# A change to a kernel

A Trainium2 kernel in Tile for eight cores. Each change is traced through the code before it is run; then its result is given, and at the end why.

## The inputs

From the reference program:

~~~python
D_MODEL = 1024
BATCH = 1
SEQ = 512
DEPTH = 2
HEAD_DIM = 64
N_HEADS = D_MODEL // HEAD_DIM
ATTN_DIM = N_HEADS * HEAD_DIM
D_FF = 256 * ((8 * D_MODEL // 3 + 255) // 256)
ROPE_THETA = 10000.0
RMS_EPS = 1e-6
N_A_LAYERS = DEPTH // 2
N_B_LAYERS = DEPTH - N_A_LAYERS
MOBA_BLOCK = 256
MOBA_TOPK = 3
MOBA_Q_CHUNK = 16
DILATED_BRANCHES = ((128, 1), (512, 4), (2048, 16))
N_BRANCHES = len(DILATED_BRANCHES)
N_SUBLAYERS = 3
kernel_name = "yoco_moba_longnet_macaron_adaln"
_drawn_inputs = setup_float32
def setup_float32(seed: int = 0) -> dict:
    key = jax.random.key(0)
    ks = jax.random.split(key, 17)
    D, F = D_MODEL, D_FF
    def w(k, shape, fan_in, gain=1.0):
        return jax.random.normal(k, shape, jnp.float32) * (gain * fan_in ** -0.5)
    def norm_gain(k, shape):
        return 1.0 + 0.05 * jax.random.normal(k, shape, jnp.float32)
    return {
        "x": jax.random.normal(ks[0], (BATCH, SEQ, D), jnp.float32),
        "c": jax.random.normal(ks[1], (BATCH, D), jnp.float32),
        "ada_w": w(ks[2], (DEPTH, D, N_SUBLAYERS * 3 * D), D, 0.5),
        "ada_b": 0.02 * jax.random.normal(ks[3], (DEPTH, N_SUBLAYERS * 3 * D), jnp.float32),
        "norm_g": norm_gain(ks[4], (DEPTH, N_SUBLAYERS, D)),
        "ffn_w_gate": w(ks[5], (DEPTH, 2, D, F), D),
        "ffn_w_up": w(ks[6], (DEPTH, 2, D, F), D),
        "ffn_w_down": w(ks[7], (DEPTH, 2, F, D), F),
        "moba_w_qkv": w(ks[8], (N_A_LAYERS, D, 3 * ATTN_DIM), D),
        "moba_w_o": w(ks[9], (N_A_LAYERS, ATTN_DIM, D), ATTN_DIM),
        "kv_ada_w": w(ks[10], (D, 2 * D), D, 0.5),
        "kv_ada_b": 0.02 * jax.random.normal(ks[11], (2 * D,), jnp.float32),
        "kv_norm_g": norm_gain(ks[12], (D,)),
        "kv_w": w(ks[13], (D, N_BRANCHES * 2 * ATTN_DIM), D),
        "dil_w_q": w(ks[14], (N_B_LAYERS, D, N_BRANCHES * ATTN_DIM), D),
        "dil_w_o": w(ks[15], (N_B_LAYERS, ATTN_DIM, D), ATTN_DIM),
        "final_g": norm_gain(ks[16], (D,)),
    }
def setup_float32(seed=0):
    import zlib
    import numpy as np
    out = dict(_drawn_inputs(seed))
    spreads = {}
    factors = {'ada_b': 2.789, 'norm_g': 3.48, 'kv_ada_b': 8.0, 'kv_norm_g': 8.0}
    for name, (base, spread) in spreads.items():
        noise = np.random.default_rng([zlib.crc32(name.encode()), seed]).standard_normal(out[name].shape)
        drawn = base * np.exp(spread * noise) if base else spread * noise
        out[name] = __import__('jax').numpy.asarray(drawn.astype(out[name].dtype))
    for name, factor in factors.items():
        out[name] = (out[name] * factor).astype(out[name].dtype)
    return out
def setup_inputs():
    return {k: jnp.asarray(v).astype(jnp.bfloat16) for k, v in setup_float32(0).items()}
~~~

## The kernel

This version passes the check below. Parts that the changes do not touch are left out, as marked.

~~~python
import numpy as np
import ml_dtypes
import concourse.bass as bass
from concourse import mybir
BF = mybir.dt.bfloat16
HF = mybir.dt.float16
F32 = mybir.dt.float32
I32 = mybir.dt.int32
ALU = mybir.AluOpType
ACTF = mybir.ActivationFunctionType
AX = mybir.AxisListType
GROUPS = [list(range(8))]
S, D, F = 512, 1024, 2816
FS = F // 8
KD = D // 128
NCH = 2
T = S // NCH
TL = T // 8
FT = [(0, 128), (128, 128), (256, 96)]
NEG = -1e30
EPS = 1e-6
SH = ("core_a", "core_b", "hbm")
DIL = (1, 4, 16)
def input_shard_spec():
    return {
        "c": (None, SH),
        "ada_w": (None, SH, None),
        "kv_ada_w": (SH, None),
# ... lines 29 to 52 left out
    ang = np.arange(512, dtype=np.float64)[None, :] * inv[np.arange(128) % 32][:, None]
    sign = np.where(np.arange(128) % 64 < 32, -1.0, 1.0)[:, None]
    rope = np.concatenate([np.cos(ang), np.sin(ang) * sign], axis=1)
    return (small.astype(ml_dtypes.bfloat16), masks.astype(ml_dtypes.bfloat16),
            rope.astype(np.float32))
class Mixer:
    def __init__(self):
        self.now = 0.0
        self.sides = []
    def spawn(self, gen, delay=0.0):
        side = [self.now + delay, gen, None]
        self.sides.append(side)
        return side
    def _step(self, side):
        try:
            dt = next(side[1])
            side[0] = max(side[0], self.now) + dt
        except StopIteration as e:
            side[2] = (e.value,)
            self.sides.remove(side)
    def _advance(self):
        while True:
            due = [s for s in self.sides if s[0] <= self.now]
            if not due:
                return
            self._step(min(due, key=lambda s: s[0]))
    def main(self, gen):
        while True:
            try:
                dt = next(gen)
            except StopIteration as e:
                return e.value
            self.now += dt
            self._advance()
    def join(self, side):
        while side[2] is None:
            self.now = max(self.now, side[0])
            self._advance()
        return side[2][0]
def kernel(tc, ins, outs):
    nc = tc.nc
    out = outs[0]
    small_np, masks_np, rope_np = _tables()
    small_d = nc.inline_tensor(small_np, name="tab_small")
    masks_d = nc.inline_tensor(masks_np, name="tab_masks")
    rope_d = nc.inline_tensor(rope_np, name="tab_rope")
    with (
        tc.sbuf_pool(name="const", bufs=1) as cp,
        tc.sbuf_pool(name="work", bufs=2) as wp,
        tc.psum_pool(name="psum", bufs=1) as pp,
        tc.manual_schedule(),
    ):
        mx = Mixer()
        pid = nc.sync.partition_id()
        pid_a = nc.scalar.partition_id()
        BUFS = {"mm": 4, "at": 2, "o": 1, "bd": 1}
        def mm_ps(tag="mm"):
            return pp.tile([128, 512], F32, name=tag, tag=tag, bufs=BUFS[tag])
        chain = []
        def load(dst, src, depth=2):
            ins_ = nc.sync.dma_start(dst, src)
# ... lines 114 to 140 stand in the diff
            u = cp.tile([128, KD, FS], BF, name="wu", tag="wu", bufs=2)
            dn = cp.tile([128, 3, D], BF, name="wd", tag="wd", bufs=2)
# ... lines 143 to 148 stand in the diff
            wg[l, s], wu[l, s], wd[l, s] = g, u, dn
        load_ffn(0, 0, 8)
        load_ada((0, 1), ins["ada_w"][0, :, 3 * D:6 * D], 3 * D, load)
        load_ada((0, 2), ins["ada_w"][0, :, 6 * D:], 3 * D, load)
        wqkv = cp.tile([128, KD, 3, 128], BF, name="wqkv")
        for j in range(3):
            load(wqkv[:, :, j, :], ins["moba_w_qkv"][0, :, bass.ds(pid * 128 + j * D, 128)].rearrange("(k p) f -> p k f", p=128))
        rope = cp.tile([128, 2 * S], F32, name="rope")
        load(rope[:], rope_d[:, :])
        cos, sin = rope[:, 0:S], rope[:, S:2 * S]
        masks = cp.tile([128, 2176], BF, name="masks")
        load(masks[:], masks_d[:, :])
        m_causal, m_b1, m_b2 = masks[:, 0:512], masks[:, 512:1024], masks[:, 1024:1536]
        m_b0, m_t0, m_t01, m_m2 = masks[:, 1536:1792], masks[:, 1792:1920], masks[:, 1792:2048], masks[:, 2048:2176]
        wo = [cp.tile([128, D], BF, name=f"wo{i}") for i in range(2)]
        load(wo[0][:], ins["moba_w_o"][0, :, :])
# ... lines 165 to 174 stand in the diff
        wq = cp.tile([128, KD, 3, 128], BF, name="wq")
# ... lines 176 to 181 stand in the diff
        sel = cp.tile([128, 2], HF, name="sel")
        nc.vector.memset(sel[:], 0.0)
        nc.vector.memset(sel[0:1, 0:1], 1.0)
        nc.vector.memset(sel[64:65, 1:2], 1.0)
        stat = [cp.tile([128, 128], HF, name=f"stat{i}") for i in range(4)]
        for i in range(4):
            nc.vector.memset(stat[i][:], 0.0)
        def qk_pads(name, n):
            q = [cp.tile([128, n, S], HF, name=f"{name}q{h}") for h in range(2)]
# ... lines 191 to 208 stand in the diff
        nc.scalar.activation(cth[:], c_sb[:], ACTF.Tanh, scale=0.5)
        chalf = cp.tile([128, 1], F32, name="chalf")
        nc.vector.tensor_scalar(chalf[:], c_sb[:], 0.5, None, ALU.mult)
        csil = cp.tile([128, 1], F32, name="csil")
        nc.vector.scalar_tensor_tensor(csil[:], cth[:], 1.0, chalf[:], ALU.add, ALU.mult)
# ... lines 214 to 240 stand in the diff
            nc.vector.tensor_reduce(part[:], ps[:, 0:2 * nb].rearrange("p (b e) -> p b e", e=2), AX.X, ALU.add)
            every = cp.tile([128, 8, nb], F32, name="me", tag="me", bufs=1)
            with tc.collective(replica_groups=GROUPS, shared_outs=[every[:]], sems=1, stream="mod") as cc:
                (recv,) = cc.sems
                inc = cc.remote_dma_broadcast_einops(every[:], part[:], remote_sem=recv, repeat="R p f -> S p R f")
                cc.wait_inc(recv, inc, acquire=[every[:]])
            yield 3.0
            m = cp.tile([128, nb], F32, name=f"mod_{name}")
# ... lines 249 to 286 stand in the diff
            return y
        def send_h(c, xn, shift, dst):
            hs = f_tile("hs", HF, 4)
            nc.vector.tensor_add(hs[:], xn[:], bc_t(shift))
            with tc.collective(replica_groups=GROUPS, shared_outs=[dst], sems=1, stream=f"c{c}") as cc:
                (recv,) = cc.sems
                inc = cc.remote_dma_broadcast_einops(dst, hs[:], remote_sem=recv, repeat="R p k t -> S p R k t")
                cc.wait_inc(recv, inc, acquire=[dst])
        def h_tile():
            return wp.tile([128, 8, KD, TL], HF, name="h", tag="h", bufs=3)
        def y_tile():
            return wp.tile([128, 8, KD, TL], HF, name="ys", tag="ys", bufs=2)
        def boundary(c, ys, targets):
            rv = wp.tile([128, 8, KD * TL], HF, name="rv", tag="rv", bufs=2)
            with tc.collective(replica_groups=GROUPS, shared_outs=[rv[:]], sems=1, stream=f"c{c}") as cc:
                (recv,) = cc.sems
                inc = cc.remote_dma_broadcast_einops(rv[:], ys[:].rearrange("p s k t -> p s (k t)"), remote_sem=recv, rearrange="R p S f -> S p R f")
                cc.wait_inc(recv, inc, acquire=[rv[:]])
            yield 3.2
# ... lines 306 to 319 stand in the diff
            yield 0.7
            res = []
# ... lines 322 to 332 stand in the diff
                    dst = dst[:]
                send_h(c, xn, mods[key][1], dst)
                yield 0.9
            return res[0]
        evac_n = [0]
        def evac_scaled(dst, src, scale):
            evac_n[0] += 1
            if evac_n[0] % 2:
                nc.scalar.activation(dst, src, ACTF.Copy, scale=scale)
# ... lines 342 to 348 stand in the diff
                for k in range(KD):
                    nc.tensor.matmul(psg[0:fn, 0:T], g[:, k, f0:f0 + fn], h[:, :, k, :], start=(k == 0), stop=(k == KD - 1))
                th = wp.tile([128, T], F32, name="th", tag="th")
                nc.scalar.activation(th[0:fn, :], psg[0:fn, 0:T], ACTF.Tanh, scale=0.5)
                t2 = wp.tile([128, T], F32, name="t2", tag="t2")
                nc.vector.scalar_tensor_tensor(t2[0:fn, :], th[0:fn, :], 1.0, psg[0:fn, 0:T], ALU.add, ALU.mult)
                yield 1.05
                for k in range(KD):
                    nc.tensor.matmul(psu[0:fn, 0:T], u[:, k, f0:f0 + fn], h[:, :, k, :], start=(k == 0), stop=(k == KD - 1))
                nc.vector.tensor_mul(hid[0:fn, ft, :], t2[0:fn, :], psu[0:fn, 0:T])
# ... lines 359 to 370 stand in the diff
                    for ft in range(2):
# ... lines 372 to 380 stand in the diff
                ps2 = mm_ps()
                nc.tensor.matmul(ps2[:, 0:n], swap, qs[:], start=True, stop=True)
                for b in range(0, n, 256):
                    t1 = wp.tile([128, 256], F32, name="rt1", tag="rt1")
                    nc.vector.tensor_mul(t1[:], ps[:, b:b + 256], cos[:, t0 + b:t0 + b + 256])
                    t2 = wp.tile([128, 256], F32, name="rt2", tag="rt2")
                    nc.vector.tensor_mul(t2[:], ps2[:, b:b + 256], sin[:, t0 + b:t0 + b + 256])
                    for h in range(2):
                        r = slice(64 * h, 64 * h + 64)
                        nc.vector.tensor_add(dst[h][r, gi, t0 + b:t0 + b + 256], t1[r, :], t2[r, :])
            late = None
            for rhs_k, w, n, t0, dst, gi in jobs:
                ps = mm_ps()
                for k in range(KD):
                    nc.tensor.matmul(ps[:, 0:n], w(k), rhs_k(k), start=(k == 0), stop=(k == KD - 1))
                    if n > 256 and k == KD // 2:
                        yield 1.05
                qs = wp.tile([128, n], HF, name="qs", tag="qs")
                nc.scalar.copy(qs[:], ps[:, 0:n])
                if late:
                    tail(*late)
                yield 1.2
                late = (ps, qs, n, t0, dst, gi)
            yield from ()
            return lambda: tail(*late)
        def evac_v(ps, v, gi, ti, nt):
            pv = ps[:, 0:nt * 128].rearrange("p (a f) -> p a f", f=128)
            nc.vector.tensor_copy(v[0][:, gi, ti:ti + nt, 0:64], pv[:, :, 0:64])
            nc.scalar.copy(v[1][:, gi, ti:ti + nt, 64:128], pv[:, :, 64:128])
        def by_token(hc, h, c):
            nc.vector.tensor_copy(hc[:, :, c * T:(c + 1) * T].rearrange("p k (r t) -> p r k t", r=8), h)
        def qkv(c, h, hc):
            nt = T // 128
            late = yield from proj_rope([(lambda k: h[:, :, k, :], lambda k, j=j: wqkv[:, k, j, :], T, c * T, pads, 0) for j, pads in ((0, mq), (1, mk))])
            by_token(hc, h[:], c)
            late()
            psv = mm_ps()
            for ti in range(nt):
                t0 = c * T + ti * 128
                for k in range(KD):
                    nc.tensor.matmul(psv[:, ti * 128:(ti + 1) * 128], hc[:, k, t0:t0 + 128], wqkv[:, k, 2, :], start=(k == 0), stop=(k == KD - 1))
                yield 0.6
            evac_v(psv, mv, 0, c * nt, nt)
        def max_rows(acc, i0, q, n, at):
            ps = mm_ps(at)
            for i in range(2):
                st = stat[i0 + i]
                nc.vector.tensor_scalar(st[:, 64:65], acc[:, 2 * i:2 * i + 1], -1.0 / 64.0, None, ALU.mult)
                nc.vector.tensor_scalar(st[:, 0:1], acc[:, 2 * i + 1:2 * i + 2], -1.0 / 64.0, None, ALU.mult)
            yield 0.5
            for i in range(2):
                nc.tensor.matmul(ps[:, i * 128:(i + 1) * 128], stat[i0 + i][:], ident, start=True, stop=True)
            for h in range(2):
                r = slice(64, 65) if h == 0 else slice(0, 1)
                src = ps[r, 0:256].unsqueeze(1).to_broadcast([1, n, 256])
                nc.scalar.copy(q[h][r, :, i0 * 128:(i0 + 2) * 128], src)
            yield 0.9
        def finish_o(po):
            l = wp.tile([128, T], HF, name="l", tag="l")
            nc.scalar.copy(l[0:64, :], po[64:128, 0:T])
            nc.scalar.copy(l[64:128, :], po[0:64, T:2 * T])
            yield 0.7
            nt = T // 128
            pc = mm_ps("at")
            for i in range(nt):
                nc.tensor.matmul(pc[:, 2 * i:2 * i + 2], l[:, i * 128:(i + 1) * 128], sel[:], start=True, stop=True)
            lc = wp.tile([128, 2 * nt], F32, name="lc", tag="lc")
            nc.vector.reciprocal(lc[:], pc[:, 0:2 * nt])
            lb = wp.tile([128, 2 * nt, 64], HF, name="lb", tag="lb")
            nc.vector.tensor_copy(lb[:], lc[:].unsqueeze(2).to_broadcast([128, 2 * nt, 64]))
            yield 0.9
            pb = mm_ps("at")
            for i in range(nt):
                nc.tensor.matmul(pb[:, i * 128:(i + 1) * 128], lb[:, 2 * i:2 * i + 2, :].rearrange("p h f -> p (h f)"), ident, start=True, stop=True)
            li = wp.tile([128, T], F32, name="li", tag="li")
            nc.scalar.copy(li[:], pb[:, 0:T])
            yield 0.6
            oT = wp.tile([128, T], HF, name="oT", tag="oT")
            nc.vector.tensor_mul(oT[0:64, :], po[0:64, 0:T], li[0:64, :])
# ... lines 460 to 472 stand in the diff
            nc.vector.tensor_tensor_reduce(junk[:, 0:n], ps, mask, 1.0, -3e38, ALU.add, ALU.max, acc)
        def pass2(items, at, po, behind=2):
            late = []
            for scores, n, pv in items:
                ps = mm_ps(at)
                scores(ps)
                p = wp.tile([128, T], HF, name="pT", tag="pT", bufs=4)
                nc.scalar.activation(p[:, 0:n], ps[:, 0:n], ACTF.Exp, scale=0.125)
                late.append((pv, p))
                if len(late) > behind:
                    f, a = late.pop(0)
                    f(a)
                yield 0.4
            for f, a in late:
                f(a)
                yield 0.3
        def mm(*a, start, stop):
            nc.tensor.matmul(*a, start=start, stop=stop, skip_group_check=True)
        def moba_attn(c, at):
            q, k, v = mpads
            q0 = c * T
            tiles = range(q0 // 128, (q0 + T) // 128)
            acc = wp.tile([128, 4], F32, name="acc", tag="acc", bufs=2)
            for ii, i in enumerate(tiles):
                n = (i + 1) * 128
                for h in range(2):
                    ps = mm_ps(at)
                    nc.tensor.matmul(ps[:, 0:n], q[h][:, 0, i * 128:(i + 1) * 128], k[h][:, 0, 0:n], start=True, stop=True)
                    max_pass(ps[:, 0:n], n, m_causal[:, 512 - n:512], acc[:, 2 * ii + h:2 * ii + h + 1])
                    yield 0.3 * (i + 1) / 2
            yield 0.6
            yield from max_rows(acc, tiles[0], q, 1, at)
            po = mm_ps("o")
            items = []
            last = tiles[-1]
            for h in range(2):
                for j in range(last + 1):
                    qa, n = max(j * 128, q0), q0 + T - max(j * 128, q0)
                    diag = j * 128 >= q0
                    def scores(ps, h=h, j=j, qa=qa, n=n, diag=diag):
                        mm(ps[:, 0:n], k[h][:, 0, j * 128:(j + 1) * 128], q[h][:, 0, qa:qa + n], start=True, stop=not diag)
                        if diag:
                            mm(ps[:, 0:128], ident, m_t0, start=False, stop=True)
                    def pv(p, h=h, j=j, qa=qa, n=n):
                        mm(po[:, h * T + qa - q0:(h + 1) * T], v[h][:, 0, j, :], p[:, 0:n], start=(j == 0), stop=(j == last))
                    items.append((scores, n, pv))
            yield from pass2(items, at, po)
            return (yield from finish_o(po))
        def dil_attn(c, at):
            q, k, v = dpads
            q0 = c * T
            tiles = range(q0 // 128, (q0 + T) // 128)
            acc = wp.tile([128, 12], F32, name="acc6", tag="acc6", bufs=2)
            for ii, i in enumerate(tiles):
                for h in range(2):
                    for g in range(3):
                        k0 = max(0, (i - 1) * 128) if g == 0 else 0
                        n = (i + 1) * 128 - k0
                        mask = (m_b0[:, 256 - n:256], m_b1[:, 512 - n:512], m_b2[:, 512 - n:512])[g]
                        ps = mm_ps(at)
                        nc.tensor.matmul(ps[:, 0:n], q[h][:, g, i * 128:(i + 1) * 128], k[h][:, g, k0:k0 + n], start=True, stop=True)
# ... lines 534 to 537 left out
            mx4 = wp.tile([128, 4], F32, name="mx4", tag="mx4", bufs=2)
            nc.vector.tensor_reduce(mx4[:], acc[:].rearrange("p (a g) -> p a g", g=3), AX.X, ALU.max)
            yield from max_rows(mx4, tiles[0], q, 3, at)
            po = mm_ps("o")
            items = []
            first, last = tiles[0], tiles[-1]
            nq = T // 4
            for h in range(2):
                oh = po[:, h * T:(h + 1) * T]
                for j in [first] + [j for j in range(max(0, first - 1), last + 1) if j != first]:
                    qa, qb = max(j * 128, q0), min((j + 2) * 128, q0 + T)
                    def scores(ps, h=h, j=j, qa=qa, qb=qb):
                        n = qb - qa
                        mm(ps[:, 0:n], k[h][:, 0, j * 128:(j + 1) * 128], q[h][:, 0, qa:qb], start=True, stop=False)
                        mm(ps[:, 0:n], ident, m_t01[:, qa - j * 128:qb - j * 128], start=False, stop=True)
                    def pv(p, h=h, j=j, qa=qa, qb=qb, oh=oh):
                        mm(oh[:, qa - q0:qb - q0], v[h][:, 0, j, :], p[:, 0:qb - qa], start=(j == first), stop=False)
                    items.append((scores, qb - qa, pv))
                for g, mask in ((1, m_t0), (2, m_m2)):
                    def scores(ps, h=h, g=g, mask=mask):
                        k4 = k[h][:, g, :].rearrange("p (i x) -> p x i", x=4)
                        q4 = q[h][:, g, q0:q0 + T].rearrange("p (i x) -> p x i", x=4)
                        mm(ps[:, 0:T], ident, mask[:, q0 // 4:q0 // 4 + nq].unsqueeze(1).to_broadcast([128, 4, nq]), start=True, stop=False)
                        for r in range(4):
                            mm(ps[:, r * nq:(r + 1) * nq], k4[:, r, :], q4[:, r, :], start=False, stop=(r == 3))
                    def pv(p, h=h, g=g, oh=oh):
                        o4 = oh.rearrange("p (i x) -> p x i", x=4)
                        for r in range(4):
                            mm(o4[:, r, :], v[h][:, g, r, :], p[:, r * nq:(r + 1) * nq], start=False, stop=(g == 2 and r == 3))
                    items.append((scores, T, pv))
            yield from pass2(items, at, po)
            return (yield from finish_o(po))
        def kv_proj(hc):
            hk = hkv[:].rearrange("p c r k t -> p (c r) k t")
            late = yield from proj_rope([(lambda k: hk[:, :, k, :], lambda k, g=g: wkv[:, k, 2 * g, :], S, 0, dk, g) for g in range(3)])
            for c in range(NCH):
                by_token(hc, hkv[:, c], c)
            for g in range(3):
                psv = mm_ps()
                for ti in range(4):
                    for k in range(KD):
                        lhs = hc[:, k, ti * 128:(ti + 1) * 128] if g == 0 else hc[:, k, ti::4]
                        nc.tensor.matmul(psv[:, ti * 128:(ti + 1) * 128], lhs, wkv[:, k, 2 * g + 1, :], start=(k == 0), stop=(k == KD - 1))
                    if g == 0 and ti == 0:
                        late()
                    yield 0.53
                evac_v(psv, dv, g, 0, 4)
        def q_proj(c, h):
            late = yield from proj_rope([(lambda k: h[:, :, k, :], lambda k, g=g: wq[:, k, g, :], T, c * T, dq, g) for g in range(3)])
            late()
        def final(c, of):
            ps = mm_ps()
            for k in range(KD):
                j, e = k // 2, k % 2
                nc.tensor.matmul(ps[32 * j:32 * j + TL, e * 128:(e + 1) * 128], of[:, k, :], ident, start=True, stop=True, skip_group_check=True)
            orow = wp.tile([128, 256], BF, name="orow", tag="orow")
            nc.vector.tensor_copy(orow[:], ps[:, 0:256])
            oall = wp.tile([128, 8, 256], BF, name="oall", tag="rv", bufs=2)
            with tc.collective(replica_groups=GROUPS, shared_outs=[oall[:]], sems=1, stream=f"c{c}") as cc:
                (recv,) = cc.sems
                inc = cc.remote_dma_broadcast_einops(oall[:], orow[:], remote_sem=recv, repeat="R p f -> S p R f")
                cc.wait_inc(recv, inc, acquire=[oall[:]])
            for j in range(4):
                nc.sync.dma_start(out[0, c * T:(c + 1) * T, j * 256:(j + 1) * 256].rearrange("(r t) d -> t r d", t=TL), oall[32 * j:32 * j + TL])
# ... lines 602 to 635 stand in the diff
        hc = wp.tile([128, KD, S], HF, name="hc", tag="hc", bufs=1)
# ... lines 637 to 652 stand in the diff
        mx.join(m1)
        b0 = mx.spawn(boundary(0, ys, [((1, 0), None), ("kv", hkv[:, 0])]))
        ys = mx.main(ffn(0, 1, 1, mx.join(b1)))
        b1 = mx.spawn(boundary(1, ys, [((1, 0), None), ("kv", hkv[:, 1])]))
        ys = mx.main(ffn(1, 0, 0, mx.join(b0)))
        b0 = mx.spawn(boundary(0, ys, [((1, 1), None)]))
        ys = mx.main(ffn(1, 0, 1, mx.join(b1)))
        b1 = mx.spawn(boundary(1, ys, [((1, 1), None)]))
        hc = wp.tile([128, KD, S], HF, name="hc", tag="hc", bufs=1)
        mx.main(kv_proj(hc))
# ... lines 663 to 672 stand in the diff
        ys = mx.main(ffn(1, 1, 1, mx.join(b1)))
        final(0, mx.join(b0))
        b1 = mx.spawn(boundary(1, ys, [(None, None)]))
        final(1, mx.join(b1))
~~~

## The check

Each version is built for the chip and then run in the instruction-level simulator with its race detector on. The run must end, and the outputs must be finite and agree with the reference within bounds. A version can fail by a data race, a semaphore race, a deadlock, NaN or inf, wrong values, a read of memory that it has not written, or a refusal by the build. The simulator fills memory that was never written with NaN and refuses most reads of bytes that still belong to an earlier tile. Tile gives a tile its slot at its first write; tiles of one tag take their slots in the order in which the code first writes them, while other ready work may be reordered; a deadlock over slots is found when the kernel is built.

## Change 1, to the kernel above

~~~diff
--- before.py
+++ after.py
@@ -114,27 +114,29 @@
             if len(chain) >= depth:
                 tc.add_manual_dep(ins_.ins, chain[-depth].ins.name, mybir.DependencyInfo(mybir.DependencyClass.Sync, mybir.DependencyReason.DATA), reason="load depth")
             chain.append(ins_)
+        warm = cp.tile([128, 4], HF, name="warm")
+        nc.vector.memset(warm[:, 0:1], 0.0)
+        nc.vector.memset(warm[:, 1:2], 1.0)
+        nc.vector.memset(warm[:, 2:3], 64.0)
+        nc.scalar.activation(warm[:, 3:4], warm[:, 0:1], ACTF.Tanh)
         c_sb = cp.tile([128, 1], BF, name="c_sb")
         nc.sync.dma_start(c_sb[:], ins["c"][0, :].rearrange("(p o) -> p o", o=1))
         ada = {}
         def load_ada(key, src, n, how):
-            ada[key] = cp.tile([128, 3 * D], BF, name="ada", tag="ada", bufs=3)
+            ada[key] = cp.tile([128, 3 * D], BF, name="ada", tag="ada", bufs=4)
             for b in range(0, n, D):
                 how(ada[key][:, b:b + D], src[:, b:b + D])
-        load_ada((0, 0), ins["ada_w"][0, :, 0:3 * D], 3 * D, nc.sync.dma_start)
+        ada[0, 0] = cp.tile([128, 3 * D], BF, name="ada", tag="ada", bufs=4)
+        for b in range(0, 2 * D, D):
+            nc.sync.dma_start(ada[0, 0][:, b:b + D], ins["ada_w"][0, :, b:b + D])
         small = cp.tile([128, 256], BF, name="small")
         nc.scalar.dma_start(small[:], small_d[:, :])
         ident, swap = small[:, 0:128], small[:, 128:256]
         xrow = cp.tile([64, D], BF, name="xrow")
         for c in range(NCH):
             nc.scalar.dma_start(xrow[c * TL:(c + 1) * TL, :], ins["x"][0, bass.ds(pid_a * TL + c * T, TL), :])
-        vrow = cp.tile([64, 128], BF, name="vrow")
-        nc.scalar.dma_start(vrow[0:48, :], ins["norm_g"][:, :, :].rearrange("l s (k p) -> (l s k) p", p=128))
         brow = [cp.tile([72, 128], BF, name=f"brow{l}") for l in range(2)]
         kbrow = cp.tile([16, 128], BF, name="kbrow")
-        nc.scalar.dma_start(brow[0][:], ins["ada_b"][0, :].rearrange("(b p) -> b p", p=128))
-        nc.scalar.dma_start(vrow[48:56, :], ins["kv_norm_g"][:].rearrange("(k p) -> k p", p=128))
-        nc.scalar.dma_start(vrow[56:64, :], ins["final_g"][:].rearrange("(k p) -> k p", p=128))
         wg, wu, wd = {}, {}, {}
         def load_ffn(l, s, depth=2):
             g = cp.tile([128, KD, FS], BF, name="wg", tag="wg", bufs=2)
@@ -143,6 +145,8 @@
             for t, w in ((g, "ffn_w_gate"), (u, "ffn_w_up")):
                 for k in range(0, KD, 4):
                     load(t[:, k:k + 4, :], ins[w][l, s, k * 128:(k + 4) * 128, :].rearrange("(k p) f -> p k f", p=128), depth)
+            if (l, s) == (0, 0):
+                load(ada[0, 0][:, 2 * D:], ins["ada_w"][0, :, 2 * D:3 * D], depth)
             load(dn[:, 0, :], ins["ffn_w_down"][l, s, 0:128, :], depth)
             load(dn[:, 1, :], ins["ffn_w_down"][l, s, 128:256, :], depth)
             load(dn[0:96, 2, :], ins["ffn_w_down"][l, s, 256:352, :], depth)
@@ -165,10 +169,6 @@
         load_ffn(0, 1)
         load(brow[1][:], ins["ada_b"][1, :].rearrange("(b p) -> b p", p=128))
         load(kbrow[:], ins["kv_ada_b"][:].rearrange("(b p) -> b p", p=128))
-        for j in range(3):
-            load_ada((1, j), ins["ada_w"][1, :, 3 * j * D:3 * (j + 1) * D], 3 * D, load)
-        load_ada("kv", ins["kv_ada_w"][:, :], 2 * D, load)
-        load_ffn(1, 0)
         wkv = cp.tile([128, KD, 6, 128], BF, name="wkv")
         for j in range(6):
             load(wkv[:, :, j, :], ins["kv_w"][:, bass.ds(pid * 128 + j * D, 128)].rearrange("(k p) f -> p k f", p=128))
@@ -176,6 +176,10 @@
         for j in range(3):
             load(wq[:, :, j, :], ins["dil_w_q"][0, :, bass.ds(pid * 128 + j * D, 128)].rearrange("(k p) f -> p k f", p=128))
         load(wo[1][:], ins["dil_w_o"][0, :, :])
+        for j in range(3):
+            load_ada((1, j), ins["ada_w"][1, :, 3 * j * D:3 * (j + 1) * D], 3 * D, load)
+        load_ada("kv", ins["kv_ada_w"][:, :], 2 * D, load)
+        load_ffn(1, 0)
         load_ffn(1, 1)
         ones = cp.tile([128, 128], BF, name="ones")
         nc.vector.memset(ones[:], 1.0)
@@ -191,18 +195,23 @@
             k = [cp.tile([128, n, S], HF, name=f"{name}k{h}") for h in range(2)]
             v = [cp.tile([128, n, 4, 128], HF, name=f"{name}v{h}") for h in range(2)]
             return q, k, v
+        def fill(dst, n, which):
+            nc.scalar.copy(dst, which.to_broadcast([which.shape[0], n]))
         def fill_pads(pads):
             q, k, v = pads
-            for h in range(2):
-                other = slice(64, 128) if h == 0 else slice(0, 64)
-                one = slice(64, 65) if h == 0 else slice(0, 1)
-                nc.vector.memset(q[h][other], 0.0)
-                yield 0.8
-                nc.vector.memset(k[h][other], 0.0)
-                nc.vector.memset(k[h][one], 64.0)
-                yield 0.8
-                nc.vector.memset(v[h][:, :, :, other], 1.0)
-                yield 0.8
+            n = q[0].shape[1]
+            for g in range(n):
+                for h in range(2):
+                    other = slice(64, 128) if h == 0 else slice(0, 64)
+                    one = slice(64, 65) if h == 0 else slice(0, 1)
+                    fill(q[h][other, g, :], S, warm[other, 0:1])
+                    yield 0.6
+                    fill(k[h][other, g, :], S, warm[other, 0:1])
+                    yield 0.6
+                    fill(k[h][one, g, :], S, warm[one, 2:3])
+                    yield 0.6
+                    nc.scalar.copy(v[h][:, g, :, other], warm[:, 1:2].unsqueeze(2).to_broadcast([128, 4, 64]))
+                    yield 0.6
         mpads = mq, mk, mv = qk_pads("mo", 1)
         dpads = dq, dk, dv = qk_pads("di", 3)
         cth = cp.tile([128, 1], F32, name="cth")
@@ -214,27 +223,36 @@
         cact = cp.tile([128, 2], BF, name="cact")
         nc.vector.tensor_copy(cact[:, 0:1], csil[:])
         nc.vector.tensor_sub(cact[:, 1:2], csil[:], cact[:, 0:1])
+        vrow = cp.tile([64, 128], BF, name="vrow")
+        nc.scalar.dma_start(vrow[0:48, :], ins["norm_g"][:, :, :].rearrange("l s (k p) -> (l s k) p", p=128))
+        nc.scalar.dma_start(brow[0][:], ins["ada_b"][0, :].rearrange("(b p) -> b p", p=128))
+        nc.scalar.dma_start(vrow[48:56, :], ins["kv_norm_g"][:].rearrange("(k p) -> k p", p=128))
+        nc.scalar.dma_start(vrow[56:64, :], ins["final_g"][:].rearrange("(k p) -> k p", p=128))
+        for _ in fill_pads(mpads):
+            pass
         def row_to_cols(row, n, name):
             ps = mm_ps("at")
             nc.tensor.matmul(ps[:, 0:n], row, ident[0:n, 0:n], start=True, stop=True)
             t = cp.tile([128, n], F32, name=name)
             nc.vector.tensor_copy(t[:], ps[:, 0:n])
             return t
-        mods = {}
+        mods, gates = {}, {}
         gcol = [None]
-        def sub_mods(key, m, gidx, name, gate_mul):
-            shift, scale = m[:, 0:8], m[:, 8:16]
-            gs = cp.tile([128, 8], F32, name=f"gs_{name}")
-            nc.vector.scalar_tensor_tensor(gs[:], scale, 1.0, gcol[0][:, gidx * 8:(gidx + 1) * 8], ALU.add, ALU.mult)
-            gt = None
-            if gate_mul is not None:
-                gt = cp.tile([128, 8], F32, name=f"gt_{name}")
-                nc.vector.tensor_scalar(gt[:], m[:, 16:24], gate_mul, None, ALU.mult)
-            mods[key] = gs, shift, gt
-        def mod_part(keys, nb, bias, name, subs):
+        def gains(key, m, gidx):
+            gs = cp.tile([128, 8], F32, name=f"gs{gidx}")
+            nc.vector.scalar_tensor_tensor(gs[:], m[:, 8:16], 1.0, gcol[0][:, gidx * 8:(gidx + 1) * 8], ALU.add, ALU.mult)
+            mods[key] = gs, m[:, 0:8]
+        def gate(key, m, by):
+            gates[key] = cp.tile([128, 8], F32, name=f"gt{key[0]}{key[1]}")
+            nc.vector.tensor_scalar(gates[key][:], m, by, None, ALU.mult)
+        def sub_mods(key, m, gidx):
+            gains(key, m, gidx)
+            gate(key, m[:, 16:24], 1.0 if key[1] == 1 else 0.25)
+        def mod_part(blocks, bias, name, use):
+            nb = len(blocks)
             ps = mm_ps("at")
-            for b in range(nb):
-                nc.tensor.matmul(ps[:, 2 * b:2 * b + 2], ada[keys[b // 24]][:, (b % 24) * 128:(b % 24 + 1) * 128], cact[:], start=True, stop=True)
+            for b, (key, e) in enumerate(blocks):
+                nc.tensor.matmul(ps[:, 2 * b:2 * b + 2], ada[key][:, e * 128:(e + 1) * 128], cact[:], start=True, stop=True)
                 if b % 8 == 7:
                     yield 0.5
             part = cp.tile([128, nb], F32, name=f"mp_{name}")
@@ -249,38 +267,35 @@
             nc.vector.tensor_reduce(m[:], every[:].rearrange("p r f -> p f r"), AX.X, ALU.add)
             nc.vector.tensor_add(m[:], m[:], bias())
             yield 0.7
-            for i, (key, gidx, gate_mul) in enumerate(subs):
-                sub_mods(key, m[:, i * 24:min(nb, (i + 1) * 24)], gidx, f"{name}{i}", gate_mul)
-        xres = [cp.tile([128, KD, TL], F32, name=f"xres{c}") for c in range(NCH)]
+            use(m)
+        xall = cp.tile([128, KD, NCH * TL], F32, name="xall")
+        xres = [xall[:, :, c * TL:(c + 1) * TL] for c in range(NCH)]
         def bc_k(ap):
             return ap.unsqueeze(1).to_broadcast([128, KD, TL])
         def bc_t(ap):
             return ap.unsqueeze(2).to_broadcast([128, KD, TL])
         def f_tile(name, dt=F32, bufs=2):
             return wp.tile([128, KD, TL], dt, name=name, tag=name, bufs=bufs)
-        def col(name, dt=F32):
-            return wp.tile([128, TL], dt, name=name, tag=name, bufs=2)
-        def square(c):
-            sq = f_tile("sq", BF)
-            nc.scalar.activation(sq[:], xres[c][:], ACTF.Square)
-            return sq
+        def col(name, n, dt=F32, bufs=2):
+            return wp.tile([128, 2 * TL], dt, name=name, tag=name, bufs=bufs)[:, 0:n]
         def rstd(sq, ps):
+            n = sq.shape[2]
             for k in range(KD):
                 nc.tensor.matmul(ps, ones[:], sq[:, k, :], start=(k == 0), stop=(k == KD - 1))
-            ms = col("ms")
-            nc.vector.tensor_scalar(ms[:], ps, 1.0 / D, EPS, ALU.mult, ALU.add)
-            y = col("rs")
-            sh = col("rsh", I32)
-            nc.vector.tensor_scalar(sh[:], ms[:].bitcast(I32), 1, None, ALU.logical_shift_right)
-            nc.vector.tensor_scalar(y[:].bitcast(I32), sh[:], -1, 0x5F3759DF, ALU.mult, ALU.add)
+            ms = col("ms", n)
+            nc.vector.tensor_scalar(ms, ps, 1.0 / D, EPS, ALU.mult, ALU.add)
+            y = col("rs", n)
+            sh = col("rsh", n, I32)
+            nc.vector.tensor_scalar(sh, ms.bitcast(I32), 1, None, ALU.logical_shift_right)
+            nc.vector.tensor_scalar(y.bitcast(I32), sh, -1, 0x5F3759DF, ALU.mult, ALU.add)
             yield 0.7
             for it in range(2):
-                a = col("rsa")
-                nc.vector.tensor_mul(a[:], y[:], y[:])
-                b = col("rsb")
-                nc.vector.scalar_tensor_tensor(b[:], a[:], -0.5, ms[:], ALU.mult, ALU.mult)
-                y2 = wp.tile([128, TL], F32, name="rsy", tag="rsy", bufs=4)
-                nc.vector.scalar_tensor_tensor(y2[:], b[:], 1.5, y[:], ALU.add, ALU.mult)
+                a = col("rsa", n)
+                nc.vector.tensor_mul(a, y, y)
+                b = col("rsb", n)
+                nc.vector.scalar_tensor_tensor(b, a, -0.5, ms, ALU.mult, ALU.mult)
+                y2 = col("rsy", n, bufs=4)
+                nc.vector.scalar_tensor_tensor(y2, b, 1.5, y, ALU.add, ALU.mult)
                 y = y2
                 if it == 0:
                     yield 0.7
@@ -306,14 +321,15 @@
             bd = mm_ps("bd")
             for r in range(8):
                 nc.tensor.matmul(bd[:, 0:KD * TL], ident, rv[:, r, :], start=(r == 0), stop=(r == 7))
-            xv = xres[c][:].rearrange("p k t -> p (k t)")
-            nc.vector.tensor_add(xv, bd[:, 0:KD * TL], xv)
+            x = xres[c]
+            nc.vector.tensor_add(x, bd[:, 0:KD * TL].rearrange("p (k t) -> p k t", k=KD), x)
             yield 1.5
-            sq = square(c)
+            sq = f_tile("sq", BF)
+            nc.scalar.activation(sq[:], x, ACTF.Square)
             xg = []
             for key, _ in targets:
                 t = f_tile("xg")
-                nc.vector.tensor_mul(t[:], xres[c][:], bc_t(mods[key][0] if key else gcol[0][:, 56:64]))
+                nc.vector.tensor_mul(t[:], x, bc_t(mods[key][0] if key else gcol[0][:, 56:64]))
                 xg.append(t)
             yield 0.5
             y = yield from rstd(sq, bd[:, 256:256 + TL])
@@ -322,11 +338,11 @@
             for t, (key, dst) in zip(xg, targets):
                 if key is None:
                     of = f_tile("hs", HF, 4)
-                    nc.vector.tensor_mul(of[:], t[:], bc_k(y[:]))
+                    nc.vector.tensor_mul(of[:], t[:], bc_k(y))
                     res.append(of)
                     continue
                 xn = f_tile("xn")
-                nc.vector.tensor_mul(xn[:], t[:], bc_k(y[:]))
+                nc.vector.tensor_mul(xn[:], t[:], bc_k(y))
                 if dst is None:
                     dst = h_tile()
                     res.append(dst)
@@ -342,7 +358,7 @@
             else:
                 nc.vector.tensor_scalar(dst, src, scale, None, ALU.mult)
         def ffn(l, s, c, h):
-            g, u, dn, gate = wg[l, s], wu[l, s], wd[l, s], mods[l, 2 * s][2]
+            g, u, dn = wg[l, s], wu[l, s], wd[l, s]
             hid = wp.tile([128, 3, T], HF, name="hid", tag="hid")
             for ft, (f0, fn) in enumerate(FT):
                 psg, psu = mm_ps(), mm_ps()
@@ -359,12 +375,11 @@
                 yield 1.05
             ys = y_tile()
             pairs = []
+            gt = gates[l, 2 * s]
             def down(m, ft):
                 f0, fn = FT[ft]
                 ps = pairs[m // 2][:, (m % 2) * T:(m % 2 + 1) * T]
                 nc.tensor.matmul(ps, dn[0:fn, ft, m * 128:(m + 1) * 128], hid[0:fn, ft, :], start=(ft == 0 and m % 2 == 0), stop=(ft == 2 and m % 2 == 1), skip_group_check=True)
-                if ft == 2:
-                    evac_scaled(ys[:, :, m, :], ps.rearrange("p (s t) -> p s t", s=8), gate[:, m:m + 1])
             for m0 in range(0, KD, 4):
                 for m in range(m0, m0 + 4, 2):
                     pairs.append(mm_ps())
@@ -372,9 +387,13 @@
                         down(m, ft)
                         down(m + 1, ft)
                     yield 0.52
-                for m in range(m0, m0 + 4):
+                for m in range(m0, m0 + 4, 2):
                     down(m, 2)
-                    yield 0.13
+                    down(m + 1, 2)
+                    for e in (m, m + 1):
+                        src = pairs[m // 2][:, (e % 2) * T:(e % 2 + 1) * T]
+                        evac_scaled(ys[:, :, e, :], src.rearrange("p (s t) -> p s t", s=8), gt[:, e:e + 1])
+                    yield 0.26
             return ys
         def proj_rope(jobs):
             def tail(ps, qs, n, t0, dst, gi):
@@ -460,13 +479,15 @@
             nc.vector.tensor_mul(oT[64:128, :], po[64:128, T:2 * T], li[64:128, :])
             yield 0.8
             return oT
-        def out_proj(oT, w, gate):
+        def out_proj(oT, w, gt):
             ys = y_tile()
-            for m in range(KD):
+            for m in range(0, KD, 2):
                 ps = mm_ps()
-                nc.tensor.matmul(ps[:, 0:T], w[:, m * 128:(m + 1) * 128], oT[:], start=True, stop=True)
-                evac_scaled(ys[:, :, m, :], ps[:, 0:T].rearrange("p (s t) -> p s t", s=8), gate[:, m:m + 1])
-                yield 0.2
+                for e in (0, 1):
+                    nc.tensor.matmul(ps[:, e * T:(e + 1) * T], w[:, (m + e) * 128:(m + e + 1) * 128], oT[:], start=True, stop=True)
+                for e in (0, 1):
+                    evac_scaled(ys[:, :, m + e, :], ps[:, e * T:(e + 1) * T].rearrange("p (s t) -> p s t", s=8), gt[:, m + e:m + e + 1])
+                yield 0.4
             return ys
         def max_pass(ps, n, mask, acc):
             junk = wp.tile([128, 512], BF, name="junk", tag="junk")
@@ -602,34 +623,38 @@
         def alone(gen):
             return mx.main(gen)
         bcol = {}
-        gcol[0] = row_to_cols(vrow[:], 64, "gcol")
-        bcol[0] = row_to_cols(brow[0][:], 72, "bcol0")
-        m00 = mx.spawn(mod_part([(0, 0)], 24, lambda: bcol[0][:, 0:24], "00", [((0, 0), 0, 0.25)]))
-        mx.main(iter([0.1, 1.6, 0.5]))
         psx = mm_ps()
         for k in range(KD):
             nc.tensor.matmul(psx[:, k * 64:(k + 1) * 64], xrow[:, k * 128:(k + 1) * 128], ident[0:64, 0:64], start=True, stop=True)
-        first = []
-        for c in range(NCH):
-            nc.vector.tensor_copy(xres[c][:], psx[:].rearrange("p (k t) -> p k t", k=KD)[:, :, c * TL:(c + 1) * TL])
-            sq = square(c)
-            y = alone(rstd(sq, mm_ps("bd")[:, 256:256 + TL]))
-            xn = f_tile("xn")
-            nc.vector.tensor_mul(xn[:], xres[c][:], bc_k(y[:]))
-            first.append(xn)
-        mx.join(m00)
+        px = psx[:].rearrange("p (k t) -> p k t", k=KD)
+        sq2 = wp.tile([128, KD, NCH * TL], BF, name="sq2", tag="xn2", bufs=1)
+        nc.scalar.activation(sq2[:], px, ACTF.Square)
+        nc.vector.tensor_copy(xall[:], px)
+        newton = rstd(sq2, mm_ps("bd")[:, 0:NCH * TL])
+        next(newton)
+        m00 = mod_part([((0, 0), e) for e in range(16)], lambda: bcol[0][:, 0:16], "00", lambda m: gains((0, 0), m, 0))
+        for _ in range(3):
+            next(m00)
+        gcol[0] = row_to_cols(vrow[:], 64, "gcol")
+        bcol[0] = row_to_cols(brow[0][:], 72, "bcol0")
+        y = alone(newton)
+        xn2 = wp.tile([128, KD, NCH * TL], F32, name="xn2", tag="xn3", bufs=1)
+        nc.vector.tensor_mul(xn2[:], xall[:], y.unsqueeze(1).to_broadcast([128, KD, NCH * TL]))
+        alone(m00)
         hs = []
         for c in range(NCH):
             t = f_tile("xg")
-            nc.vector.tensor_mul(t[:], first[c][:], bc_t(mods[0, 0][0]))
+            nc.vector.tensor_mul(t[:], xn2[:, :, c * TL:(c + 1) * TL], bc_t(mods[0, 0][0]))
             h = h_tile()
             send_h(c, t, mods[0, 0][1], h[:])
             hs.append(h)
-        m01 = mx.spawn(mod_part([(0, 1), (0, 2)], 48, lambda: bcol[0][:, 24:72], "01", [((0, 1), 1, 1.0), ((0, 2), 2, 0.25)]), 6.0)
-        mx.spawn(fill_pads(mpads), 1.0)
-        mx.spawn(fill_pads(dpads), 8.0)
+        def use01(m):
+            sub_mods((0, 1), m[:, 0:24], 1)
+            sub_mods((0, 2), m[:, 24:48], 2)
+        g00 = mx.spawn(mod_part([((0, 0), e) for e in range(16, 24)], lambda: bcol[0][:, 16:24], "0g", lambda m: gate((0, 0), m[:], 0.25)), 0.5)
+        m01 = mx.spawn(mod_part([((0, j), e) for j in (1, 2) for e in range(24)], lambda: bcol[0][:, 24:72], "01", use01), 6.0)
+        mx.spawn(fill_pads(dpads), 12.0)
         ys = mx.main(ffn(0, 0, 0, hs[0]))
-        mx.join(m01)
         b0 = mx.spawn(boundary(0, ys, [((0, 1), None)]))
         ys = mx.main(ffn(0, 0, 1, hs[1]))
         b1 = mx.spawn(boundary(1, ys, [((0, 1), None)]))
@@ -637,16 +662,19 @@
         mx.main(qkv(0, mx.join(b0), hc))
         a0 = mx.spawn(moba_attn(0, "at"))
         mx.main(qkv(1, mx.join(b1), hc))
-        ys = mx.main(out_proj(mx.join(a0), wo[0], mods[0, 1][2]))
+        ys = mx.main(out_proj(mx.join(a0), wo[0], gates[0, 1]))
         b0 = mx.spawn(boundary(0, ys, [((0, 2), None)]))
         oT = mx.main(moba_attn(1, "mm"))
-        ys = mx.main(out_proj(oT, wo[0], mods[0, 1][2]))
+        ys = mx.main(out_proj(oT, wo[0], gates[0, 1]))
         b1 = mx.spawn(boundary(1, ys, [((0, 2), None)]))
         def late_mods():
             bcol[1] = row_to_cols(brow[1][:], 72, "bcol1")
             kbcol = row_to_cols(kbrow[:], 16, "kbcol")
-            yield from mod_part([(1, 0), (1, 1), (1, 2)], 72, lambda: bcol[1][:], "10", [((1, s), 3 + s, 1.0 if s == 1 else 0.25) for s in range(3)])
-            yield from mod_part(["kv"], 16, lambda: kbcol[:], "kv", [("kv", 6, None)])
+            def use1(m):
+                for s in range(3):
+                    sub_mods((1, s), m[:, s * 24:(s + 1) * 24], 3 + s)
+            yield from mod_part([((1, s), e) for s in range(3) for e in range(24)], lambda: bcol[1][:], "1", use1)
+            yield from mod_part([("kv", e) for e in range(16)], lambda: kbcol[:], "kv", lambda m: gains("kv", m, 6))
         m1 = mx.spawn(late_mods())
         hkv = cp.tile([128, NCH, 8, KD, TL], HF, name="hkv")
         ys = mx.main(ffn(0, 1, 0, mx.join(b0)))
@@ -663,10 +691,10 @@
         mx.main(q_proj(0, mx.join(b0)))
         a0 = mx.spawn(dil_attn(0, "at"))
         mx.main(q_proj(1, mx.join(b1)))
-        ys = mx.main(out_proj(mx.join(a0), wo[1], mods[1, 1][2]))
+        ys = mx.main(out_proj(mx.join(a0), wo[1], gates[1, 1]))
         b0 = mx.spawn(boundary(0, ys, [((1, 2), None)]))
         oT = mx.main(dil_attn(1, "mm"))
-        ys = mx.main(out_proj(oT, wo[1], mods[1, 1][2]))
+        ys = mx.main(out_proj(oT, wo[1], gates[1, 1]))
         b1 = mx.spawn(boundary(1, ys, [((1, 2), None)]))
         ys = mx.main(ffn(1, 1, 0, mx.join(b0)))
         b0 = mx.spawn(boundary(0, ys, [(None, None)]))
~~~

### Trace

1. Hunks in order:
   - `warm` tile (HF, 4 columns), three DVE memsets and one ACT Tanh. Tag `ada` goes from 3 to 4 slots. `ada[0,0]` is loaded as two blocks, the third moving into `load_ffn(0,0,8)`. The `vrow`/`brow[0]` loads move later on the ACT queue.
   - Load order: `wkv`, `wq`, `wo[1]` now precede the layer-1 `ada` loads and `load_ffn(1,0)`.
   - `fill_pads` moves from DVE memsets to ACT copies of `warm`; the `mpads` fill is emitted at once.
   - `mods` splits into `mods`/`gates`; `mod_part` takes a block list.
   - `xres` becomes slices of `xall`; the `col` tiles double to 2*TL; `rstd` takes its width from `sq.shape[2]`.
   - `ffn` and `out_proj` evacuate PSUM in pairs of columns.
   - The prologue is rewritten with `sq2` (tag `xn2`), `xn2` (tag `xn3`), `next(m00)` three times, and a new spawn `g00`; the join of `m01` is removed.

2. Fills. `fill(q[h][other, g, :], S, warm[other, 0:1])` broadcasts [64,1] to [64,512], and the v copy broadcasts [128,1,1] to [128,4,64] into `v[h][:, g, :, other]`, also [128,4,64]. Columns 0, 1, 2 of `warm` hold 0, 1, 64, all memset before use. The 64.0 row is written after the zero fill, on the same tile, so Tile orders them. This covers the same bytes as the old memsets.

3. Are `ada` slots safe? The tile order is (0,0),(0,1),(0,2),(1,0),(1,1),(1,2),kv. With four slots, (1,1) waits for (0,0), (1,2) for (0,1), and kv for (0,2). The last readers are `g00` and `m01`, whose inputs are loaded earlier in the sync order. `load_ffn(1,0)` waits for ffn(0,0), which needs none of the later loads. No cycle forms.

4. Does `gates[0,0]` exist when `gt = gates[l, 2 * s]` runs?
   - `alone(newton)` adds 0.7 and `alone(m00)` adds 0.7, so now = 1.4 at the spawns. `g00` is due at 1.9.
   - ffn steps to 2.45: g00 does its matmuls, next due 2.95. At 3.50: reduce and collective, due 6.50. At 4.55 and 5.60 nothing. At 6.65: sum and bias, due 7.35. At 7.70: `gate(...)` runs.
   - ffn resumes after its sixth yield at 7.70, so the key is present. Closed by `_advance` running before the next `next(gen)`.

5. Does removing `mx.join(m01)` leave `mods[0,1]` unset? `m01` is due at 7.4 and takes six matmul steps, at 7.70, 8.22, 8.74, 9.26, 9.78 and 10.30. The collective goes out at 10.82, the sum at 13.97, and `use01` at 15.02. Boundary 0 is spawned at 10.82, first stepped at 11.87, due 15.07, runs its `bd` matmuls at 16.07, and reads `mods[key][0]` only after a further 1.5. The dictionary is filled in time.

6. `m00` with 16 blocks yields at b=7, b=15 and after the collective, which the three `next` calls consume. `bcol[0]` and `gcol[0]` are assigned before `alone(m00)` resumes into the bias add and `gains`. Tag `me` has one slot; m00's sum is emitted before g00's broadcast, and g00's sum (6.65) before m01's (10.82).

7. Values and PSUM.
   - `px` column c*32+t matches `xall[:, :, c*TL:(c+1)*TL]`. `rstd` on 64 columns uses `bd` 0:64, and `y` is [128,64].
   - In `out_proj`, two 256-column groups share one bank. Each is a single matmul with start, so the second start clears only bits, and the first group's data stays, as the Trainium skill's PSUM page states.
   - `down` keeps its start on ft 0 with even m; the odd half finds clear bits and overwrites. Both halves finish before either evacuation. Tags at 2, mm 4, o 1, bd 1 still make eight banks.

8. Is there SBUF room? Growth is 6144 for `ada`, 3072 for `sq2`/`xn2`, 1792 for the `col` tiles, about 11 KB. The total, in bytes per partition, is added up. Pool `const`:
   - warm and c_sb 10; ada 24576; small 512; xrow 2048; vrow, brow, kbrow 1024: 28170.
   - wg 11264, wu 11264, wd 12288: 62986.
   - wqkv 6144, rope 4096, masks 4352, wo 4096, wkv 12288, wq 6144: 100106.
   - ones 256, sel 4, stat 1024, mo pads 6144, di pads 18432: 125966.
   - small columns 16, gcol/bcol/kbcol 896, mp and mod 1280, me 2304, gs and gt 416, xall 2048, hkv 8192: 141118.

9. Pool `work` (two slots unless stated):
   - h 3×4096, ys 8192, rv 8192: 28672.
   - hs 2048, sq 1024, xg 2048, xn 2048: 35840.
   - five cols 2560, rsy 1024, sq2 1024, xn2 2048: 42496.
   - hid 3072, th and t2 4096, qs 2048, rt1 and rt2 4096: 55808.
   - l 1024, lc 64 (padded), lb 1024, li 2048, oT 1024, junk 2048: 63040.
   - acc, acc6, mx4 256 (padded); pT 2048; orow 1024; hc 8192: 74560.

10. The sum is 141118 + 74560 = 215678 bytes. The Trainium skill's SBUF page gives 224 KiB active less 16 KiB of descriptor scratch, about 208 KiB, which is 212992. The new version is over by about 2.6 KiB, before padding of the const tiles. The version before comes to roughly 204.6 KB and fits, consistent with its passing. Every tag counted has a printed shape and slot count; no removed tile offsets the growth (`xres`'s two tiles equal `xall`). The fourth `ada` slot alone would still fit; with the two prologue tiles and the wider columns it does not.

11. Weighing: ordering, gate timing and values all close. The one fault found is space, met at allocation before anything runs. The doubt is whether the allocator enforces the scratch reserve at exactly that size. The forecast is that the build refuses the kernel for lack of SBUF.

Verdict before the run: the build refuses it (chance of passing: 33 in 100).

### Result

The version was refused by the build.

~~~text
ValueError: Not enough space for pool "work" with 72.8125 kb per partition, max_allocated=0 in MemoryType.SB. There was 69.84375 kb per partition left
Pool allocated at kernel.py:119
~~~

## Trying a fix

Steps 8 to 10 found this fault. Step 9's 74560 bytes are the message's 72.8125 kb for pool "work"; 69.84375 kb were left, so 3040 bytes are missing. The one-shot prologue tiles `sq2` and `xn2` hold 3072 in tags of their own and can borrow tag `hc`, idle until `qkv`.

~~~diff
--- before.py
+++ after.py
@@ -628,5 +628,5 @@
             nc.tensor.matmul(psx[:, k * 64:(k + 1) * 64], xrow[:, k * 128:(k + 1) * 128], ident[0:64, 0:64], start=True, stop=True)
         px = psx[:].rearrange("p (k t) -> p k t", k=KD)
-        sq2 = wp.tile([128, KD, NCH * TL], BF, name="sq2", tag="xn2", bufs=1)
+        sq2 = wp.tile([128, KD, NCH * TL], BF, name="sq2", tag="hc", bufs=1)
         nc.scalar.activation(sq2[:], px, ACTF.Square)
         nc.vector.tensor_copy(xall[:], px)
@@ -639,5 +639,5 @@
         bcol[0] = row_to_cols(brow[0][:], 72, "bcol0")
         y = alone(newton)
-        xn2 = wp.tile([128, KD, NCH * TL], F32, name="xn2", tag="xn3", bufs=1)
+        xn2 = wp.tile([128, KD, NCH * TL], F32, name="xn2", tag="hc", bufs=1)
         nc.vector.tensor_mul(xn2[:], xall[:], y.unsqueeze(1).to_broadcast([128, KD, NCH * TL]))
         alone(m00)
~~~

Pool "work" falls by 3072 bytes to 69.8125 kb, 32 bytes under what was left. The shared slot is written in the order `sq2`, `xn2`, `hc`, `hc`: the matmuls of `rstd` read `sq2` before `xn2` exists, and both multiplies into `xg` read `xn2` before `qkv` writes `hc`. No cycle forms. The risks are the thin margin and a second fault hidden by the refusal; the traced order and timing make a pass likely. Chance of passing: 86 in 100.

The patched version passed the check.

The run confirms that the pool fits, by 32 bytes from the message's figures, and that the refusal hid no second fault that the check finds; the patched version was not run on a chip. The patch cures the fault for the check. It gives up no overlap: `xn2` already needs the result of `rstd`, and `hc` comes after its readers through `h`. The 4096-byte slots of `tag="h"` are large enough too, but that variant was not run.

## Why change 1 failed

The rule that decides is the builder's comparison of the pool's demand with what pool "const" leaves. Each tag reserves its slots times its largest tile for the pool's life, however short the use. Before the change nothing but spare room protected these lines: the prologue reused `xn` and `sq`, which `boundary` needs anyway. The likely limit, about 208 KiB, is the Trainium skill's SBUF size less the descriptor scratch.

On a chip. The build refuses this version, so no program exists and nothing reaches a chip.

The trace in hindsight. The deciding steps, 8 to 10, hold. Step 10's 215678 is 2686 above 212992, while the message gives a shortage of 3040. If 212992 is the limit, the 354 between them lies in "const", which step 10 called "before padding"; rounding the tiny tiles to 32 bytes explains 194 of it, and the remaining 160 are not explained by printed lines.

Recounted, the wider columns, the fourth `ada` slot and `warm` alone leave 32 bytes, so the two prologue tiles tip it, as step 10 says; the patched version passed with that margin. Step 11's doubt, whether the reserve is enforced, is settled as far as the refusal shows. The gate timing of steps 4 and 5 recounts correctly.

To carry over. When a change gives tiles new tags, adds slots or widens the largest tile of a tag while SBUF is nearly full, total every tag in bytes against the usable SBUF; each tag keeps its reservation for the pool's life.
